# Bidirectional RWKV scan, banded attention and a routed mixture of experts

A Trainium2 kernel in Tile, and a series of changes to it. Each change is traced through the code, then its result is given.

The kernel normalises the input, splits it into float32r high and low parts, and projects it with TensorE. It then runs a 64-step chunked scan for both directions at once, with attention and expert stages after it. In the scan, `prep` builds per-tile operands for four heads at a time, `invert` solves the chunk triangles on VectorE and GpSimd, and `step` carries the state `St` through PSUM tiles. Direction `d` of head group `hh` lives on the partitions `half[d]`, so the two groups place the directions on opposite halves. The generator `dense` is interleaved with the scan as filler work. Tile derives the semaphores and slot waits from the tile accesses.

## The inputs

The reference program's inputs, by name, type and shape:

~~~text
x: float32 [1, 2048, 1024]
positions: int32 [1, 2048]
norm1_g: float32 [1, 1024]
w_in: float32 [1, 1024, 6144]
mu_prev: float32 [1, 1792]
mu_next: float32 [1, 1792]
w_decay0: float32 [1, 2, 512]
w_decay_up: float32 [1, 2, 64, 512]
a_gate0: float32 [1, 2, 512]
a_gate_up: float32 [1, 2, 64, 512]
g_up: float32 [1, 128, 512]
k_k: float32 [1, 512]
k_a: float32 [1, 512]
r_k: float32 [1, 8, 64]
gn_w: float32 [1, 512]
gn_b: float32 [1, 512]
w_rwkv_out: float32 [1, 512, 1024]
q_norm_g: float32 [1, 64]
k_norm_g: float32 [1, 64]
w_attn_out: float32 [1, 256, 1024]
b_merge: float32 [1, 2, 1024]
w_out: float32 [1, 1024, 1024]
norm2_g: float32 [1, 1024]
w_router_group: float32 [1, 1024, 4]
b_router_group: float32 [1, 4]
w_router_expert: float32 [1, 1024, 32]
b_router_expert: float32 [1, 32]
w_gate: float32 [1, 32, 1024, 512]
w_up: float32 [1, 32, 1024, 512]
w_down: float32 [1, 32, 512, 1024]
~~~

## The kernel

This version passes the check below. Parts that the changes do not touch are left out, as marked.

~~~python
import math
from contextlib import ExitStack
from itertools import chain
import concourse.bass as bass
import concourse.tile as tile
from concourse import mybir
from concourse._compat import with_exitstack
F32 = mybir.dt.float32
F32R = mybir.dt.float32r
I32 = mybir.dt.int32
U32 = mybir.dt.uint32
AF = mybir.ActivationFunctionType
OP = mybir.AluOpType
AX = mybir.AxisListType
PSUM = bass.MemoryType.PSUM
DRAM = bass.MemoryType.DRAM
T = 2048
D = 1024
KT = D // 128
NT = T // 128
H = 8
N = 64
HD = H * N
CH = 32
RC = 1792
AC = 2304
AH = 4
NE = 32
DE = 512
EPS = 1e-6
GN_EPS = 64e-5
CS = 11
FILL_PREP, FILL_FIRST, FILL_STEP, FILL_INV, FILL_LAST = 4, 6.5, (3.1, 3.1, 3.1), 6.5, 2.5
@with_exitstack
def hybrid_layer_kernel(ctx, tc, x, positions, norm1_g, w_in, mu_prev, mu_next, w_decay0, w_decay_up, a_gate0,
# ... lines 36 to 39 left out
    V, S, G, PE = nc.vector, nc.scalar, nc.gpsimd, nc.tensor
    ctx.enter_context(nc.allow_low_precision("float32r parts of an exact float32 split"))
    counter = [0]
    def mk(pool, shape, dt, tag=None, **kw):
        counter[0] += 1
        return pool.tile(shape, dt, tag=tag or f"u{counter[0]}", name=f"{tag or 'u'}_{counter[0]}", **kw)
    def pool(name, bufs=1, space=None, stack=None, **kw):
        if space is not None:
            kw["space"] = space
        return (stack or ctx).enter_context(tc.tile_pool(name=name, bufs=bufs, **kw))
    dram = pool("dram", space=DRAM)
    def scratch(name, shape, dt=F32):
        return mk(dram, shape, dt, tag=name)
    xf = x.rearrange("b (i p) d -> (b i) p d", p=128)
    xq = x[0].rearrange("(q m j) d -> q j m d", q=4, j=4)
    winT = w_in[0].rearrange("(k p) c -> p k c", p=128)
    hT_d = scratch("hT_d", [4, 128, 4, 2, 2, 512], F32R)
    rkk_d = scratch("rkk_d", [12, 128, T])
    v_d = scratch("v_d", [T, HD])
# ... lines 59 to 64 left out
    inv_d = scratch("inv_d", [H, T])
    bon_d = scratch("bon_d", [2, H, T])
    cst = pool("cst")
    ident = mk(cst, [128, 128], F32, "ident")
# ... lines 69 to 72 left out
    P = mk(sxp, [128, 72], F32, "prmT")
    DP = mk(sxp, [128, 64], F32, "drv")
# ... lines 75 to 78 left out
    def rsqrt(pl, y, v, shape, tag):
        t = mk(pl, shape, F32, tag)
        V.tensor_scalar(y.bitcast(I32), v.bitcast(I32), 1, None, op0=OP.logical_shift_right)
        V.tensor_scalar(y.bitcast(I32), y.bitcast(I32), -1, 0x5F3759DF, op0=OP.mult, op1=OP.add)
        for _ in range(3):
            V.tensor_tensor(t, y, y, op=OP.mult)
            V.scalar_tensor_tensor(t, t, -0.5, v, op0=OP.mult, op1=OP.mult)
            V.scalar_tensor_tensor(y, t, 1.5, y, op0=OP.add, op1=OP.mult)
    hp2 = pool("hp2", 1, None, stS, side="right")
    wp2 = pool("wp2", 1, None, stS, side="right")
    NRAW, NWH = 2, 5
# ... lines 90 to 92 left out
    def by_residue(ap):
        return ap.rearrange("p (j m) -> p j m", j=4)
    def natural(ap):
        return ap.rearrange("p (m j) -> p j m", j=4)
    def quarter(pl, tag, **kw):
        return [mk(pl, [128, 2, 2, 512], F32R, tag + (str(a) if not kw else ""), **kw) for a in range(4)]
    def columns(c, a):
        raw = mk(wp2, [128, KT // 2, 128], F32, "raw2", bufs=NRAW)
        (nc.sync if c % 2 else nc.scalar).dma_start(raw, winT[:, 4 * a:4 * a + 4, c * 128:(c + 1) * 128])
        wh = mk(wp2, [128, 2, KT // 2, 128], F32R, "wh2", bufs=NWH)
        S.activation(wh[:, 0], raw, AF.Copy)
        V.tensor_tensor(wh[:, 1], raw, wh[:, 0], op=OP.subtract)
        return wh
    def parameters(pl):
        prow = mk(pl, [72, 128], F32, "prow", bufs=1)
        r0 = 0
        for ap, n in ((mu_prev[0].rearrange("(c p) -> c p", p=128), 14),
                      (mu_next[0].rearrange("(c p) -> c p", p=128), 14),
                      (w_decay0[0].rearrange("d (c p) -> (d c) p", p=128), 8),
                      (a_gate0[0].rearrange("d (c p) -> (d c) p", p=128), 8),
                      (k_k[0].rearrange("(c p) -> c p", p=128), 4),
                      (k_a[0].rearrange("(c p) -> c p", p=128), 4),
# ... lines 115 to 128 left out
    with ExitStack() as st:
        ps1 = pool("ps1", 2, PSUM, st)
        ps2 = pool("ps2", 2, PSUM, st)
        hp = pool("hT", 1, None, st)
        hq = [quarter(hp2, "hk", bufs=4) if q == 0 else quarter(hp, f"hq{q}") for q in range(3)]
        hk0 = hq[0]
        upu = pool("upu", 1, None, st)
        s0 = ExitStack()
        xa = pool("xa", 4, None, s0)
        with ExitStack() as s1:
# ... lines 139 to 144 left out
            for f in range(2):
                pg = mk(ps1, [128, 512], F32, "tp")
                PE.matmul(pg, grow[:, D:], grow[:, f * 512:(f + 1) * 512], start=True, stop=True)
                V.tensor_copy(g1[:, f * 512:(f + 1) * 512], pg)
            for i2 in range(NT // 2):
                q, j0 = i2 // 2, i2 % 2 * 2
                if i2 == 6:
                    s0.close()
                    hq.append(quarter(pool("hT3", 1, None, st), "hq3"))
                if i2 == 1:
                    parameters(xp)
# ... lines 156 to 169 left out
                for k2 in range(KT // 2):
                    pt = mk(ps1, [128, 2, 256], F32, "tp")
                    for kk in range(2):
                        for j in range(2):
                            k = 2 * k2 + kk
                            PE.transpose(pt[:, kk, j * 128:(j + 1) * 128], xt[:, j, k * 128:(k + 1) * 128], ident)
                    hv = hq[q][k2][:, :, :, j0 * 128:j0 * 128 + 256]
                    S.activation(hv[:, :, 0], pt, AF.Copy)
                    V.tensor_tensor(hv[:, :, 1], pt, hv[:, :, 0], op=OP.subtract)
        with ExitStack() as s1:
# ... lines 180 to 214 left out
        def normalise(pr):
            for i4 in range(4):
                ts_ = slice(i4 * 512, (i4 + 1) * 512)
                kr = mk(up, [128, 512], F32, "vs", bufs=2)
                nc.sync.dma_start(kr, rkk_d[4 + pr, :, ts_])
                ib = mk(up, [128, 512], F32, "vs", bufs=2)
                for e in range(2):
                    nc.scalar.dma_start(ib[e * 64:(e + 1) * 64],
                                        inv_d[2 * pr + e:2 * pr + e + 1, ts_].to_broadcast([64, 512]))
                V.scalar_tensor_tensor(kr, ib, P[:, 44 + pr:45 + pr], kr, op0=OP.mult, op1=OP.mult)
                nc.sync.dma_start(rkk_d[8 + pr, :, ts_], kr)
        for n_, c in enumerate([4, 5, 6, 7, 12, 13, 0, 1, 2, 3, 8, 9, 10, 11]):
            whs = [columns(c, a) for a in range(2)] if n_ else first
            u = mk(upu, [128, T + 2], F32, "u", bufs=2)
            V.memset(u[:, 0:1], 0.0)
            V.memset(u[:, T + 1:T + 2], 0.0)
            for q in range(4):
                pp = mk(ps2, [128, 512], F32, "pp", bufs=3)
                n = 0
                for k in range(KT):
                    for a, b in ((0, 0), (0, 1), (1, 0)):
                        PE.matmul(pp, whs[k // 4][:, a, k % 4], hq[q][k // 2][:, k % 2, b], start=n == 0,
                                  stop=n == 3 * KT - 1)
                        n += 1
                S.activation(natural(u[:, 1 + q * 512:1 + (q + 1) * 512]), by_residue(pp), AF.Copy)
            dst = sx if c == 12 else mk(up, [128, T], F32, "m")
            S.activation(dst, u[:, 1:T + 1], AF.Copy, scale=DP[:, c:c + 1])
            V.scalar_tensor_tensor(dst, u[:, 0:T], P[:, c:c + 1], dst, op0=OP.mult, op1=OP.add)
            V.scalar_tensor_tensor(dst, u[:, 2:T + 2], P[:, 14 + c:15 + c], dst, op0=OP.mult, op1=OP.add)
            if c < 8:
                nc.sync.dma_start(rkk_d[c], dst)
            if 4 <= c < 8:
                pr = c - 4
                S.activation(u[:, 0:T], dst, AF.Square, scale=P[:, 44 + pr:45 + pr])
                for i in range(NT):
                    o = ssq[:, :128].rearrange("p (h i) -> p h i", h=H)[:, 2 * pr:2 * pr + 2, i]
                    PE.matmul(o, u[:, i * 128:(i + 1) * 128], blk, start=True, stop=True)
            elif 8 <= c < 12:
                for i4 in range(4):
# ... lines 254 to 257 left out
                    vs = mk(up, [128, 512], F32, "vs", bufs=2)
                    S.activation(vs, pt, AF.Copy)
                    nc.sync.dma_start(v_d.rearrange("(i p) f -> p i f", p=128)[:, i4 * 4:i4 * 4 + 4,
                                                                              (c - 8) * 128:(c - 7) * 128],
                                      vs.rearrange("p (i f) -> p i f", i=4))
            elif c == 12:
                S.activation(sx[0:64], sx[0:64], AF.Tanh)
            elif c == 13:
                S.activation(dst, dst, AF.Tanh, scale=0.5)
                V.tensor_scalar(dst, dst, 0.5, 0.5, op0=OP.mult, op1=OP.add)
                nc.sync.dma_start(sg_d, dst)
            if c == 7:
                sv = mk(up, [128, 128], F32, "sv")
                V.tensor_scalar(sv, ssq[:, :128], 1e-24, None, op0=OP.max)
                iv = mk(up, [128, 128], F32, "iv")
                rsqrt(up, iv, sv, [128, 128], "rk")
                pt = mk(ps1, [128, 512], F32, "tp")
                PE.transpose(pt[:, :128], iv, ident)
                ivT = mk(up, [128, 128], F32, "ivT")
                V.tensor_copy(ivT, pt[:, :128])
                nc.sync.dma_start(inv_d.rearrange("h (i p) -> (h i) p", p=128), ivT)
            if 1 <= n_ <= 4:
                for a in range(4):
                    G.dma_start(hT_d[n_ - 1, :, a], hq[n_ - 1][a])
            if 5 <= n_ <= 8:
                normalise(n_ - 5)
    NC = T // CH
    stB = ctx.enter_context(ExitStack())
    sc = pool("scan", 1, None, stB)
    wk = pool("wk", 1, None, stB)
    WC = mk(sc, [128, NC, H], F32, "WC")
    qrow = mk(wk, [40, 128], F32, "Zs")
    for d in range(2):
        ds_ = slice(d * 64, d * 64 + 64)
        for e in range(2):
            es = slice(e * 4, e * 4 + 4)
            nc.sync.dma_start(qrow[e * 4:e * 4 + 4, ds_], w_decay0[0, d ^ e].rearrange("(h n) -> h n", n=N)[es])
            nc.sync.dma_start(qrow[8 + e * 4:12 + e * 4, ds_], a_gate0[0, d ^ e].rearrange("(h n) -> h n", n=N)[es])
        nc.sync.dma_start(qrow[16:24, ds_], k_a[0].rearrange("(h n) -> h n", n=N))
        nc.sync.dma_start(qrow[24:32, ds_], k_a[0].rearrange("(h n) -> h n", n=N))
        nc.sync.dma_start(qrow[32:40, ds_], r_k[0])
    Q = mk(sc, [128, 40], F32, "Q")
    upw = mk(sc, [128, 2, HD], F32, "upw")
    nc.sync.dma_start(upw[0:64], w_decay_up[0].rearrange("d p c -> p d c"))
    nc.sync.dma_start(upw[64:128], a_gate_up[0].rearrange("d p c -> p d c"))
    msk = mk(sc, [128, 2, 64], F32, "msk")
    V.memset(msk, 1.0)
    for d in range(2):
        sg = -1 if d == 0 else 1
        for r in range(2):
            blk32 = msk[0:32, d, r * 32:(r + 1) * 32]
            G.affine_select(blk32, blk32, pattern=[[-sg, 32]], compare_op=OP.is_ge, fill=0.0, base=r - 1,
                            channel_multiplier=sg)
    for p in range(1, 4):
        V.tensor_copy(msk[p * 32:(p + 1) * 32], msk[0:32])
    rst = mk(sc, [128, 512], F32, "rst")
    V.memset(rst, 1.0)
    V.memset(rst[:, 0:512:CH], 0.0)
    dirc = mk(sc, [128, 2, 3], F32, "dirc")
    CDEC = -0.5 * math.exp(-0.5)
    for e in range(2):
        for d in range(2):
            for c, vals in enumerate(((CDEC, -CDEC), (0.0, -1.0), (-1.0, 0.0))):
                V.memset(dirc[(d ^ e) * 64:(d ^ e) * 64 + 64, e, c:c + 1], vals[d])
    psA = pool("psA", 1, PSUM, stB)
    pq = mk(psA, [128, 512], F32, "pre", bufs=2)
    PE.transpose(pq[:, :40], qrow, ident[:40, :40])
    V.tensor_scalar(Q[:, 0:16], pq[:, 0:16], 0.5, None, op0=OP.mult)
    V.tensor_scalar(Q[:, 16:24], pq[:, 16:24], -0.5, 1.0, op0=OP.mult, op1=OP.add)
# ... lines 327 to 332 left out
    AR, BT, UV = {}, {}, {}
    MR = [mk(sc, [128, 3, 2, H, 64], F32, f"M{d}") for d in range(2)]
    rkk = rkk_d.rearrange("(w a) (e n) t -> n w a e t", w=3, e=2)
    fl = "p a b -> p (a b)"
    def load_v(i):
        uv = UV[i] = mk(sc, [128, 4, HD], F32, "uv", bufs=2)
        vc = v_d.rearrange("(c s) f -> c s f", s=CH)
        for j in range(4 * i, 4 * i + 4):
            for d, c in enumerate((j, NC - 1 - j)):
                p = c % 2 * 64
                nc.sync.dma_start(uv[p + 32:p + 64, j % 4], vc[c])
    def add_v(i, d):
        uv, M = UV[i], MR[d][:, i % 3]
        pa = mk(psA, [128, 2, H // 2, N], F32, "pre", bufs=2)
        for s in range(4):
            c = s if d == 0 else 3 - s
            for h in range(H):
                p, o = c % 2 * 64, c % 2 * 64 + h % 2 * 32
                PE.matmul(pa[o:o + 32, s // 2, h // 2], M[p + 32:p + 64, c // 2, h, 0:CH],
                          uv[p + 32:p + 64, s, h * N:(h + 1) * N], start=True, stop=True)
        for p in range(2):
            s = p if d == 0 else 1 - p
            for e in range(2):
                o = p * 64 + e * 32
                S.activation(uv[p * 64:p * 64 + 32, s::2].rearrange("p s (h e n) -> p s h e n", e=2, n=N)[:, :, :, e],
                             pa[o:o + 32], AF.Copy)
    def prep(i, hh):
        ti = (i, NT - 1 - i)
        dec, mA, mB = (dirc[:, hh, c:c + 1] for c in range(3))
        half = [slice((d ^ hh) * 64, (d ^ hh) * 64 + 64) for d in range(2)]
        tk = [slice(t * 128, (t + 1) * 128) for t in ti]
        ld = mk(wk, [128, 3, 4, 128], F32, "ld", bufs=1)
        for d in range(2):
            for w in range(3):
                nc.sync.dma_start(ld[half[d], w].rearrange("n (a e) t -> n a e t", e=2),
                                  rkk[:, w, 2 * hh:2 * hh + 2, :, tk[d]])
        r, k, kk = (ld[:, w] for w in range(3))
        t = [mk(wk, [128, 4, 128], F32, f"t{m}") for m in range(2)]
        for m in range(2):
            z = mk(psA, [128, 4, 128], F32, "pre", bufs=2)
            for h4 in range(4):
                h = hh * 4 + h4
                for d in range(2):
                    PE.matmul(z[half[d], h4], upw[m * 64:(m + 1) * 64, d, h * 64:(h + 1) * 64],
                              sx[m * 64:(m + 1) * 64, tk[d]], start=True, stop=True)
            for h4 in range(4):
                o = 8 * m + hh * 4 + h4
                S.activation(t[m][:, h4], z[:, h4], AF.Tanh, scale=0.5, bias=Q[:, o:o + 1])
            yield
        lw, ta = t
        V.tensor_scalar(lw, lw, 1.0, dec, op0=OP.add, op1=OP.mult)
        cs = mk(wk, [128, 4, 128], F32, "cs")
        V.tensor_tensor_scan(cs.rearrange(fl), rst, lw.rearrange(fl), 0.0, op0=OP.mult, op1=OP.add)
        wa = mk(wk, [128, 4, 128], F32, "wa")
        V.scalar_tensor_tensor(wa, lw, mB, cs, op0=OP.mult, op1=OP.add)
        S.activation(wa, wa, AF.Exp)
        V.scalar_tensor_tensor(lw, lw, mA, cs, op0=OP.mult, op1=OP.add)
        wi = mk(wk, [128, 4, 128], F32, "wi")
        S.activation(wi, lw, AF.Exp, scale=-1.0)
        S.activation(lw, lw, AF.Exp)
        hs = slice(hh * 4, hh * 4 + 4)
        S.activation(WC[half[0], 4 * i:4 * i + 4, hs].rearrange("p c h -> p h c"), cs[half[0], :, CH - 1::CH], AF.Exp)
        for c in range(4):
            j = 4 * i + 2 - c
            if j >= 0:
                S.activation(WC[half[1], j, hs], cs[half[1], :, c * CH + CH - 1], AF.Exp, scale=-1.0)
        yield
        kf = mk(wk, [128, 4, 128], F32, "cs")
        for h4 in range(4):
            h = hh * 4 + h4
            S.activation(kf[:, h4], ta[:, h4], AF.Identity, scale=Q[:, 24 + h:25 + h], bias=Q[:, 16 + h:17 + h])
        V.tensor_scalar(ta, ta, 1.0, -0.5, op0=OP.add, op1=OP.mult)
        V.tensor_tensor(kf, kf, k, op=OP.mult)
        ar = AR[i, hh] = mk(sc, [128, 4, 4, 64], F32, "ar", bufs=6)
        bt = BT[i, hh] = mk(sc, [128, 2, 4, 128], F32, "bt", bufs=6)
        bk = mk(wk, [128, 4, 4, 64], F32, "bk")
        def q4(ap):
            return ap.rearrange("p a (c t) -> p a c t", t=CH)
        V.tensor_tensor(bk[:, :, :, CH:], q4(kf), q4(wi), op=OP.mult)
        G.tensor_tensor(kf, kf, r, op=OP.mult)
        G.tensor_tensor(ta, ta, kk, op=OP.mult)
        V.tensor_tensor(bk[:, :, :, :CH], q4(ta), q4(wi), op=OP.mult)
        V.tensor_tensor(ar[:, :, :, :CH], q4(kk), q4(wa), op=OP.mult)
        V.tensor_tensor(ar[:, :, :, CH:], q4(r), q4(lw), op=OP.mult)
        yield
        for cp in range(2):
            pt = mk(psA, [128, 4, 128], F32, "pre", bufs=2)
            for h4 in range(4):
                PE.transpose(pt[:, h4], bk[:, h4, 2 * cp:2 * cp + 2].rearrange("p c x -> p (c x)"), ident)
            S.activation(bt[:, cp], pt, AF.Copy)
        yield
        pm = [mk(psA, [128, 2, 4, 64], F32, "pre", bufs=2) for _ in range(2)]
        for cp in range(2):
            for h4 in range(4):
                for p in range(2):
                    c = 2 * cp + p
                    for d in range(2):
                        PE.matmul(pm[d][p * 64:(p + 1) * 64, cp, h4], bk[half[d], h4, c], ar[half[d], h4, c], start=True,
                                  stop=True)
        for d in range(2):
            V.tensor_tensor(MR[d][:, i % 3, :, hs], pm[d], msk[:, d, None, None, :].to_broadcast([128, 2, 4, 64]),
                            op=OP.mult)
            if d == 0:
                yield
        yield
        pb = mk(psA, [128, 4, 128], F32, "pre", bufs=2)
        for h4 in range(4):
            PE.matmul(pb[h4 * 32:(h4 + 1) * 32, 0], rkb[:, hh * 4 + h4], kf[:, h4], start=True, stop=True)
        bs = mk(wk, [128, 128], F32, "bs")
        S.activation(bs, pb[:, 0], AF.Copy)
        for d in range(2):
            nc.sync.dma_start(bon_d[d, hs, tk[d]], bs[d ^ hh:128:32])
    def invert(jj):
        X = mk(wk, [128, CH, CH], F32, "bk")
        views = []
        lo, hi = sorted(((2 * jj) % 3, (2 * jj + 1) % 3))
        for d in range(2):
            M = MR[d][:, lo:hi + 1:hi - lo].rearrange("p i c h x -> p i (c h) x")
            for p in range(2):
                g = (2 * d + p) * 32
                src = M[p * 64:p * 64 + 32, :, :, 0:CH].rearrange("p i q t -> p t i q")
                xv = X[g:g + 32] if d == 1 else X[g:g + 32].rearrange("p x y -> p y x")
                xv = xv.rearrange("p t (i q) -> p t i q", i=2)
                V.transpose(xv, src)
                views.append((src, xv))
        L = mk(wk, [128, CH - CS, CH], F32, "ld", bufs=1)
        S.activation(L, X[:, CS:], AF.Copy)
        V.memset(X.rearrange("p a b -> p (a b)")[:, 0:CH * CH:CH + 1], 1.0)
        tmps = [mk(wk, [128, 512], F32, tag) for tag in ("Zs", "Ys")]
        for m in range(1, CH - 1):
            a = CH - 1 - m
            for eng, tmp, c0, c1 in ((V, tmps[0], 0, min(CS, m)), (G, tmps[1], CS, m)):
                n = c1 - c0
                if n <= 0:
                    continue
                col = X[:, m:m + 1, m + 1:] if m < CS or c0 else L[:, m - CS:m - CS + 1, m + 1:]
                tv = tmp[:, :n * a].rearrange("p (n a) -> p n a", a=a)
                eng.tensor_tensor(tv, col.to_broadcast([128, n, a]), X[:, c0:c1, m:m + 1].to_broadcast([128, n, a]),
                                  op=OP.mult)
                eng.tensor_tensor(X[:, c0:c1, m + 1:], X[:, c0:c1, m + 1:], tv, op=OP.add)
            if m % 5 == 0:
                yield
        for src, xv in views:
            V.transpose(src, xv)
    St = mk(sc, [128, H, 64], F32, "St", bufs=2)
    V.memset(St, 0.0)
    def step(j, between):
        nonlocal St
        last = j == NC - 1
        i = j // 4
        if j:
            V.tensor_tensor(St, St, WC[:, j - 1, :, None].to_broadcast([128, H, 64]), op=OP.mult)
        ZY = mk(psA, [128, 2, 8, 64], F32, "ZY")[:, :, 0:4]
        SU = mk(psA, [128, 2, 2, 4, 64], F32, "SU")
        Up = [SU[:, d, 1] for d in range(2)]
        cc = (j, NC - 1 - j)
        info = []
        for d, c in enumerate(cc):
            info.append((d, c % 4, (c % 2) * 64, c // 2 % 2, MR[d][:, i % 3]))
        sides = [(h, (slice((n[0] ^ e) * 64, (n[0] ^ e) * 64 + 64), *n)) for g in range(4) for e in range(2)
                 for h in (4 * e + g,) for n in info]
        uv = UV[i][:, j % 4]
        for h, (ds_, d, c4, b, qc, M) in sides if j else ():
            PE.matmul(ZY[b:b + 64, h // 4, h % 4], AR[i, h // 4][ds_, h % 4, c4], St[ds_, h], start=h % 4 == 0, stop=False,
                      skip_group_check=True)
        Zs = mk(wk, [128, 512], F32, "Zs")
        if j:
            V.tensor_tensor(Zs.rearrange("p (e f) -> p e f", e=2), ZY.rearrange("p e h n -> p e (h n)"),
                            uv.rearrange("p (e f) -> p e f", e=2), op=OP.add)
        else:
            V.tensor_copy(Zs, uv)
        between(0)
        for h in range(H):
            o = slice(h * 64, h * 64 + 64)
            for d, c4, b, qc, M in info:
                PE.matmul(Up[d][b + h % 2 * 32:b + h % 2 * 32 + 32, h // 2], M[b:b + 32, qc, h, 0:CH], Zs[b:b + 32, o],
                          start=True, stop=True)
        for d, c4, b, qc, M in info:
            uh = uv[b:b + 32].rearrange("p (h e n) -> p h e n", e=2, n=N)
            for e in range(2):
                if d == 0:
                    V.tensor_copy(uh[:, :, e], Up[d][b + e * 32:b + e * 32 + 32])
                else:
                    S.activation(uh[:, :, e], Up[d][b + e * 32:b + e * 32 + 32], AF.Copy)
        between(1)
        if not last:
            for h, (ds_, d, c4, b, qc, M) in sides:
                o = slice(h * 64, h * 64 + 64)
                PE.matmul(SU[ds_, h // 4, 0, h % 4], BT[i, h // 4][b:b + 64, qc, h % 4, ds_], uv[b:b + 64, o], start=True,
                          stop=True)
            Sn = mk(sc, [128, H, 64], F32, "St", bufs=2)
            V.tensor_tensor(Sn.rearrange("p (e h) i -> p e (h i)", e=2), SU[:, :, 0].rearrange("p e h i -> p e (h i)"),
                            St.rearrange("p (e h) i -> p e (h i)", e=2), op=OP.add)
            St = Sn
        for h in range(H):
            o = slice(h * 64, h * 64 + 64)
            for d, c4, b, qc, M in info:
                PE.matmul(ZY[b + 32:b + 64, h // 4, h % 4], M[b:b + 64, qc, h, CH:], uv[b:b + 64, o],
                          start=j + h % 4 == 0, stop=True, skip_group_check=True)
        Ys = mk(wk, [128, 512], F32, "Ys")
        if j:
            S.activation(Ys.rearrange("p (e f) -> p e f", e=2), ZY.rearrange("p e h n -> p e (h n)"), AF.Copy)
        for d, c4, b, *_ in info:
            if j == 0:
                S.activation(Ys[b + 32:b + 64].rearrange("p (e f) -> p e f", e=2),
                             ZY[b + 32:b + 64].rearrange("p e h n -> p e (h n)"), AF.Copy)
            nc.sync.dma_start(y_d[d, cc[d] * CH:(cc[d] + 1) * CH], Ys[b + 32:b + 64])
        between(2)
    ap = pool("ap", 2, None, stB)
    psD = pool("psD", 2, PSUM, stB)
    gq = mk(ap, [128, 2, N], F32, "gq", bufs=1)
    for w, gn in enumerate((q_norm_g, k_norm_g)):
        nc.sync.dma_start(gq[:, w], gn[0:1, :].to_broadcast([128, N]))
    V.tensor_scalar(gq[:, 0], gq[:, 0], N ** -0.5, None, op0=OP.mult)
    winh = w_in[0].rearrange("(a k p) c -> a p k c", a=4, p=128)
    def store(g, q, w, qs):
        cs_ = slice(w * 256, w * 256 + 256)
        if g == 0:
            nc.sync.dma_start(qkv_d[0].rearrange("(q m j) f -> q m j f", q=4, j=4)[q, :, :, cs_], qs)
        elif g == 1:
            nc.sync.dma_start(qkv_d[1].rearrange("(j q m) f -> q m j f", q=4, j=4)[q, :, :, cs_], qs)
        else:
            v5 = qkv_d[2].rearrange("(e j q p) f -> q e p j f", q=4, e=4, j=4)
            for e in range(4):
                nc.sync.dma_start(v5[q, e, :, :, cs_], qs[e::4])
    def lhs(j, tl, k, part):
        return tl[k // 2][:, k % 2, part, 128 * j:128 * j + 128]
    def panel_piece(c0, a):
        raw = mk(wp2, [128, 2, 256], F32, "raw2", bufs=NRAW)
        nc.sync.dma_start(raw, winh[a, :, :, c0:c0 + 256])
        wh = mk(wp2, [128, 2, 2, 256], F32R, "wh2", bufs=NWH)
        S.activation(wh[:, 0], raw, AF.Copy)
        V.tensor_tensor(wh[:, 1], raw, wh[:, 0], op=OP.subtract)
        return wh
    def finish(g, q, w, qs):
        if w < 2:
            q16 = qs.rearrange("p j (h n) -> p (j h) n", n=N)
            sv = mk(ap, [128, 16], F32, "sv2")
            for i8 in (slice(0, 8), slice(8, 16)):
                sq = mk(ap, [128, 8, N], F32, "sq", bufs=1)
                S.activation(sq, q16[:, i8], AF.Square)
# ... lines 574 to 590 left out
    PASS = ((0, 0), (0, 1), (1, 0))
    def dense():
# ... lines 593 to 597 left out
        for n, (q, g, w, c0) in enumerate(todo):
# ... lines 599 to 606 left out
            for u, (e, k) in enumerate(order):
# ... lines 608 to 610 left out
                if g < 3:
                    for j in range(2):
                        for m, (a, b) in enumerate(PASS):
                            PE.matmul(pp[e][:, j * 256:(j + 1) * 256], lhs(2 * e + j, hk, k, a), wk_[:, b],
                                      start=k + j + m == 0, stop=k + j + m == KT + 2, skip_group_check=True)
                else:
                    for m, (a, b) in enumerate(PASS):
                        PE.matmul(pp[e], wk_[:, a, e * 128:e * 128 + 128], hk[k // 2][:, k % 2, b],
                                  start=k + m == 0, stop=k + m == KT + 1)
                if k == KT - 1:
                    if g < 3:
                        S.activation(qs[:, 2 * e:2 * e + 2], pp[e].rearrange("p (j c) -> p j c", j=2), AF.Copy)
                        if e:
                            finish(g, q, w, qs)
                    else:
                        gs = mk(ap, [128, 512], F32, "gs", bufs=1)
                        ct = 2 * w + e
                        S.activation(natural(gs), by_residue(pp[e]), AF.Tanh, scale=0.5, bias=DP[:, 38 + ct:39 + ct])
                        nc.sync.dma_start(g_d[ct, :, q * 512:(q + 1) * 512], gs)
                if last and u % 4 == 3 and q < 3:
                    a = u // 4
                    hk[a] = mk(hp2, [128, 2, 2, 512], F32R, "hk", bufs=4)
                    nc.sync.dma_start(hk[a].bitcast(F32), hT_d[q + 1, :, a].bitcast(F32))
                if u in free and n + 1 < len(todo):
                    nxt.append(panel_piece(todo[n + 1][3], free[u]))
                yield
            wt = nxt
    dn = dense()
    owed = [0]
    def fill(n):
        owed[0] += n
        while owed[0] >= 1:
            owed[0] -= 1
            next(dn, None)
    def mixed(gens, n):
        for g in gens:
            for _ in g:
                fill(n)
            fill(n)
# ... lines 650 to 661 left out
            def between(n):
                next(side, None)
                fill(FILL_STEP[n] if more else FILL_LAST)
# ... lines 665 to 680 left out
    REST = [32 if s == 0 else 0 if s % 2 == 0 else 64 if s < 8 else 32 for s in range(NE)]
    CAP = 128 + max(REST)
    NB = 32
    rt = pool("route", 1)
    OVS = mk(rt, [128, 2, NT], F32, "OVS")
    IDX1 = mk(rt, [128, NE], I32, "IDX1")
    IDX2 = mk(rt, [64, NE], I32, "IDX2")
    RK = mk(rt, [128, 2, NT], F32, "RK")
    EID = mk(rt, [128, 2, NT], F32, "EID")
# ... lines 690 to 696 left out
    TOK = mk(rt, [128, NT], F32, "TOK")
    TW = mk(rt, [128, 2, NT, 2], F32, "TW")
    BE = mk(rt, [1, NB], I32, "BE")
    NOV = mk(rt, [1, 1], I32, "NOV")
    EOF = mk(rt, [1, NE], I32, "EOF")
    rnk = mk(rt, [2 * NE, 1], F32, "rnk")
    io = mk(rt, [128, CAP], F32, "io")
    G.iota(io, pattern=[[1, CAP]], base=0, channel_multiplier=0, allow_small_or_imprecise_dtypes=True)
    G.iota(TOK, pattern=[[128, NT]], base=0, channel_multiplier=1, allow_small_or_imprecise_dtypes=True)
    tri = mk(rt, [128, 128], F32, "tri")
    V.memset(tri, 1.0)
# ... lines 708 to 740 left out
    for g in (2, 1, 0):
# ... lines 742 to 745 left out
        for i0 in range(0, NT, nb):
            first, end = (max(i0 - 1, 0), min(i0 + nb + 1, NT)) if g == 0 else (i0, i0 + nb)
            QK = mk(at, [128, 4, 512], F32, "QK", bufs=2)
            for i in range(first, end):
# ... lines 750 to 753 left out
                for c in range(own, 4):
                    PE.transpose(pt[:, c], raw[:, c * 128:(c + 1) * 128], ident)
                S.activation(QK[:, own:, (i - first) * 128:(i - first + 1) * 128], pt[:, own:], AF.Copy)
            for i in range(i0, i0 + nb):
                lo = i // n_sub * n_sub
                hi = lo + n_sub
                m = 1 if i == lo else 2 if i == hi - 1 else 0
                li = i - first
                own = slice(li * 128, li * 128 + 128)
                bA, bC = 2 * li - (i > lo), 2 * li + 1 + (i < hi - 1)
                v0 = mk(at, [128, 256], F32, "v0", bufs=4)
# ... lines 765 to 770 left out
                for e in range(2):
                    es = slice(e * 64, e * 64 + 64)
                    pS = mk(psC, [128, 2, 256], F32, "s")
                    for a in range(2):
                        qT = QK[es, a, own]
                        kT = QK[es, 2 + a].rearrange("p (b s) -> p b s", s=64)
                        if g < 2:
                            PE.matmul(pS[:, a, 0:128].rearrange("p (b s) -> p b s", s=64), qT, kT[:, bA:bC + 1:bC - bA],
                                      start=True, stop=True)
                        PE.matmul(pS[:, a, 128:256], qT, QK[es, 2 + a, own], start=True, stop=True)
                    V.tensor_tensor(sm[:, e, :, c0:], pS[:, :, c0:],
                                    band[:, m, None, c0:].to_broadcast([128, 2, 256 - c0]), op=OP.add)
                ob = mk(at, [128, 264], F32, "ob", bufs=3)
                V.tensor_reduce(ob[:, 256:260].rearrange("p (a e) -> p e a", e=2), sm[:, :, :, c0:], axis=AX.X,
                                op=OP.max, negate=True)
                for h in range(4):
                    S.activation(sm[:, h % 2, h // 2, c0:], sm[:, h % 2, h // 2, c0:], AF.Exp,
                                 bias=ob[:, 256 + h:257 + h], accum_out=ob[:, 260 + h:261 + h])
                parts = []
                for n in range(c0 // 128, 2):
# ... lines 791 to 794 left out
                    if n and g < 2:
                        S.activation(tb, pb, AF.Copy)
                    else:
                        V.tensor_copy(tb, pb)
                    parts.append((tb, v0 if n else v1))
                po = mk(psC, [128, 4, N], F32, "po")
                for h in range(4):
                    for n, (tb, vt) in enumerate(parts):
                        PE.matmul(po[:, h], tb[:, h], vt[:, h * N:(h + 1) * N], start=h + n == 0,
                                  stop=h == 3 and n == len(parts) - 1, skip_group_check=True)
                S.activation(ob[:, 0:256], po.rearrange("p h n -> p (h n)"), AF.Copy)
                dst = (o_d[0].rearrange("(i m) f -> i m f", m=128)[i],
                       o_d[1].rearrange("(b m r) f -> r b m f", r=4, m=128)[i // 4, i % 4],
# ... lines 808 to 822 left out
    def split_T(dst, src, nk, ps, tag):
        for k in range(nk):
            pt = mk(ps, [128, 256], F32, tag)
            for j in range(2):
                PE.transpose(pt[:, j * 128:(j + 1) * 128], src[:, j, k * 128:(k + 1) * 128], ident)
            S.activation(dst[:, k, 0], pt, AF.Copy)
            V.tensor_tensor(dst[:, k, 1], pt, dst[:, k, 0], op=OP.subtract)
    def rwkv(q, ps, tag):
# ... lines 831 to 872 left out
    YT, OT = {}, {}
    for _ in rwkv(0, psC, "tq"):
        pass
    def weights(name, ap, kt):
        res = []
        for k in range(kt):
            raw = mk(at, [128, D], F32, "wst")
            nc.sync.dma_start(raw, ap[k * 128:(k + 1) * 128])
            wh = mk(w5, [128, 2, D], F32R, f"{name}{k}")
            S.activation(wh[:, 0], raw, AF.Copy)
            V.tensor_tensor(wh[:, 1], raw, wh[:, 0], op=OP.subtract)
            res.append(wh)
        return res
# ... lines 886 to 891 left out
    def onehot(val, n, tag):
        mx = mk(y5, [128, 2], F32, tag + "m")
        V.tensor_reduce(mx, val, axis=AX.X, op=OP.max)
        oh = mk(y5, [128, 2, n], F32, tag + "o")
        V.tensor_tensor(oh, val, mx[:, :, None].to_broadcast([128, 2, n]), op=OP.is_equal)
        V.tensor_tensor(oh, oh, desc[:, None, 0:n].to_broadcast([128, 2, n]), op=OP.mult)
        m2 = mk(y5, [128, 2], F32, tag + "x")
        V.tensor_reduce(m2, oh, axis=AX.X, op=OP.max)
        V.tensor_tensor(oh, oh, m2[:, :, None].to_broadcast([128, 2, n]), op=OP.is_equal)
        return mx, oh
    def route(q, LG):
# ... lines 903 to 928 left out
        OH = mk(y5, [128, 3, 2, 4, 8], F32, "OH")
# ... lines 930 to 949 left out
        for k in range(2):
            OW = mk(y5, [128, 2, 2, NE], F32, "OW")
# ... lines 952 to 1004 left out
    def residual(xr, mT, f):
        fs = slice(f * 512, f * 512 + 512)
        px = mk(psE, [128, 512], F32, "px")
        n = 0
        for k in range(KT):
            for a, b in PASS:
                PE.matmul(px, mT[:, k, a], wO[k][:, b, fs], start=n == 0, stop=n == 3 * KT - 1)
                n += 1
        V.scalar_tensor_tensor(xr[:, fs], px, 0.5, xr[:, fs], op0=OP.mult, op1=OP.add)
    def norm2(i, xr):
        nc.sync.dma_start(x2_d[i * 128:(i + 1) * 128], xr)
        h2 = mk(y5, [128, D], F32, "h2")
        s2 = mk(y5, [128, 1], F32, "s2")
        S.activation(h2, xr, AF.Square, accum_out=s2)
        V.tensor_scalar(s2, s2, 1.0 / D, EPS, op0=OP.mult, op1=OP.add)
        r2 = mk(y5, [128, 1], F32, "r2")
        rsqrt(y5, r2, s2, [128, 1], "rt2")
        V.scalar_tensor_tensor(h2, xr, r2, g2, op0=OP.mult, op1=OP.mult)
        nc.sync.dma_start(h2_d[i * 128:(i + 1) * 128], h2)
        return h2
# ... lines 1025 to 1039 left out
    def tail(q, LG, h2):
        yield from logits(h2, LG[:, 1])
        yield
        yield from route(q, LG)
# ... lines 1044 to 1046 left out
    for q in range(8):
# ... lines 1048 to 1053 left out
        LG = mk(y5, [128, 2, 36], F32, "LG", bufs=2)
# ... lines 1055 to 1106 left out
    def expert(e):
        return slice(e, e + 1) if isinstance(e, int) else bass.ds(e, 1)
    def piece(wsrc, e, a, kt, c, eng=V):
        raw = mk(rw, [128, kt, c], F32, "raw")
        nc.sync.dma_start(raw, wsrc[0, expert(e)].rearrange("o (a k p) c -> a p (o k) c", a=2, p=128)[a])
        wh = mk(sw, [128, 2, kt, c], F32R, "wh")
        for k in range(0, kt, kt // 2):
            ks = slice(k, k + kt // 2)
            S.activation(wh[:, 0, ks], raw[:, ks], AF.Copy)
            eng.tensor_tensor(wh[:, 1, ks], raw[:, ks], wh[:, 0, ks], op=OP.subtract)
        return raw, wh
    def load_gu(e, eng=V):
        return [piece(w, e, a, 4, 512, eng) for a in range(2) for w in (w_gate, w_up)]
    def load_dn(e):
        return [piece(w_down, e, a, 2, 1024) for a in range(2)]
    wgu = load_gu(0, G)
    def overflow_list():
# ... lines 1124 to 1157 left out
        CP = mk(xw, [128, 2, NT], F32, "CP")
# ... lines 1159 to 1168 left out
    def add_rows(src, idx):
        G.indirect_dma_start(out=x2_d, out_offset=bass.IndirectOffsetOnAxis(ap=idx, axis=0), in_=src, in_offset=None,
                             bounds_check=T - 1, oob_is_err=False, compute_op=OP.add)
    def overflow(j, pl, pp):
        pi = mk(pp, [128, 2], F32, "tx", bufs=2)
        for i in range(NT):
            for k in range(2):
                rr = mk(pl, [128, 128], F32, "orr", bufs=3)
                V.tensor_scalar(rr, io[:, 0:128], j[:, k, i:i + 1], None, op0=OP.is_equal)
                PE.matmul(pi, rr, TW[:, k, i], start=i + k == 0, stop=i + k == NT)
        ix = mk(pl, [128, 1], I32, "oix")
        V.tensor_scalar(ix, pi[:, 0:1], float(T), None, op0=OP.add)
        wv = mk(pl, [128, 1], F32, "owv")
        V.tensor_copy(wv, pi[:, 1:2])
        return ix, wv
# ... lines 1184 to 1186 left out
        def rows(ix, n, tag):
            xg = mk(xw, [n, D], F32, tag, bufs=2)
            G.indirect_dma_start(out=xg, out_offset=None, in_=h2_d,
                                 in_offset=bass.IndirectOffsetOnAxis(ap=ix, axis=0))
            return xg
        def gather(e):
            n = REST[e]
            return rows(IDX1[:, e:e + 1], 128, "xg"), rows(IDX2[0:n, e:e + 1], n, "xg2") if n else None
        def turn(xg):
            xT = mk(xw, [128, 2, KT, 128], F32R, "xT")
            for a in range(2):
                pt = mk(psX, [128, 4, 128], F32, "tx", bufs=2)
                for k in range(4):
                    PE.transpose(pt[:, k], xg[:, (4 * a + k) * 128:(4 * a + k + 1) * 128], ident)
                S.activation(xT[:, 0, 4 * a:4 * a + 4], pt, AF.Copy)
                V.tensor_tensor(xT[:, 1, 4 * a:4 * a + 4], pt, xT[:, 0, 4 * a:4 * a + 4], op=OP.subtract)
            return xT
        def turn2(xg2):
            n = xg2.shape[0]
            pt = mk(psX, [128, KT, n], F32, "tx", bufs=2)
            for k in range(KT):
                PE.transpose(pt[:, k], xg2[:, k * 128:(k + 1) * 128], ident[:n, :n])
            xT2 = mk(xw, [128, KT, n], F32, "xT2", bufs=2)
            S.activation(xT2, pt, AF.Copy)
            return xT2
# ... lines 1212 to 1295 left out
            def between():
                nonlocal xT2
                if e < NE - 1 and REST[e + 1]:
                    xT2 = turn2(gn[1])
# ... lines 1300 to 1362 left out
_INS = ['x', 'positions', 'norm1_g', 'w_in', 'mu_prev', 'mu_next', 'w_decay0', 'w_decay_up', 'a_gate0', 'a_gate_up',
# ... lines 1364 to 1366 left out
_OUTS = [((1, 2048, 1024), 'float32')]
def kernel(**inputs):
# ... lines 1369 to 1375 left out
    for name in _INS:
        a = _np.ascontiguousarray(inputs[name])
        arrays[f"in_{name}_dram"] = a
        args.append(nc.dram_tensor(f"in_{name}_dram", a.shape, _mybir.dt.from_np(a.dtype), kind="ExternalInput").ap())
    for i, (shape, dtype) in enumerate(_OUTS):
        dt = _mybir.dt.from_np(_np.dtype(dtype))
        args.append(nc.dram_tensor(f"out_{i}_dram", shape, dt, kind="ExternalOutput").ap())
# ... lines 1383 to 1387 left out
~~~

## The check

Each version is built for the chip and then run in the instruction-level simulator with its race detector on. The run must end, and the outputs must be finite and agree with the reference within bounds. A version can fail by a data race (a PSUM bank conflict among them), a semaphore race, a deadlock, NaN or inf, wrong values, a read of memory that it has not written, or a refusal by the build. The simulator fills memory that was never written with NaN and refuses most reads of bytes that still belong to an earlier tile. Tile gives a tile its slot at its first write; tiles of one tag take their slots in the order in which the code first writes them, while other ready work may be reordered; a deadlock over slots is found when the kernel is built.

## Change 1, to the kernel above

~~~diff
--- before.py
+++ after.py
@@ -420,20 +420,17 @@
             for h4 in range(4):
                 PE.transpose(pt[:, h4], bk[:, h4, 2 * cp:2 * cp + 2].rearrange("p c x -> p (c x)"), ident)
             S.activation(bt[:, cp], pt, AF.Copy)
-        yield
-        pm = [mk(psA, [128, 2, 4, 64], F32, "pre", bufs=2) for _ in range(2)]
-        for cp in range(2):
-            for h4 in range(4):
-                for p in range(2):
-                    c = 2 * cp + p
-                    for d in range(2):
-                        PE.matmul(pm[d][p * 64:(p + 1) * 64, cp, h4], bk[half[d], h4, c], ar[half[d], h4, c], start=True,
-                                  stop=True)
         for d in range(2):
-            V.tensor_tensor(MR[d][:, i % 3, :, hs], pm[d], msk[:, d, None, None, :].to_broadcast([128, 2, 4, 64]),
+            yield
+            pm = mk(psA, [128, 2, 4, 64], F32, "pre", bufs=2)
+            for cp in range(2):
+                for h4 in range(4):
+                    for p in range(2):
+                        c = 2 * cp + p
+                        PE.matmul(pm[p * 64:(p + 1) * 64, cp, h4], bk[d * 64:(d + 1) * 64, h4, c],
+                                  ar[d * 64:(d + 1) * 64, h4, c], start=True, stop=True)
+            V.tensor_tensor(MR[d][:, i % 3, :, hs], pm, msk[:, d, None, None, :].to_broadcast([128, 2, 4, 64]),
                             op=OP.mult)
-            if d == 0:
-                yield
         yield
         pb = mk(psA, [128, 4, 128], F32, "pre", bufs=2)
         for h4 in range(4):
@@ -441,7 +438,7 @@
         bs = mk(wk, [128, 128], F32, "bs")
         S.activation(bs, pb[:, 0], AF.Copy)
         for d in range(2):
-            nc.sync.dma_start(bon_d[d, hs, tk[d]], bs[d ^ hh:128:32])
+            nc.sync.dma_start(bon_d[d, hs, tk[d]], bs[d:128:32])
     def invert(jj):
         X = mk(wk, [128, CH, CH], F32, "bk")
         views = []
~~~

The change computes `pm` as one "pre" tile per direction, takes the `bk` and `ar` operands from rows `d * 64:(d + 1) * 64` instead of `half[d]`, and stores the bonus from `bs[d:128:32]`. Two things are to be checked: whether those rows of `bk` and `ar` hold direction `d` for both values of `hh`, and whether rows `bs[d:128:32]` hold the bonus that belongs in `bon_d[d, hs]`.

`half[d]` starts at row `(d ^ hh) * 64`, and `prep` loads `ld[half[d], w]` from `tk[d]`. `bk` and `ar` are computed from these rows without moving partitions, so they carry direction `d` in `half[d]`. For `hh = 0` that equals `d * 64:(d + 1) * 64`. For `hh = 1`, direction 0 is in rows 64 to 127 and direction 1 in rows 0 to 63. The new matmuls for `d = 0` then multiply rows 0 to 63, which belong to tile `NT - 1 - i`. The product is masked by `msk[:, 0]` and stored in `MR[0][:, i % 3, :, hs]` for heads 4 to 7. `d = 1` makes the opposite swap.

`kf` has the same layout. The version it starts from picks row `d ^ hh` of each group of 32, the number of the half that holds direction `d`. For `hh = 1`, `bs[d:128:32]` picks the other half, so `bon_d[0, hs, tk[0]]` receives the bonus of tile `NT - 1 - i`.

With `NT = 16`, `i` never equals `NT - 1 - i`. Heads 4 to 7 of both directions are computed from the wrong tokens, out of rows that have all been written.

Verdict: it gives wrong values.

Result: the version gave wrong values.

~~~text
output 0 (1, 2048, 1024): relative error 1.139e+00 (under 2e-2 is asked for); farthest at (0, 503, 159): 14.21407699584961 for -17.56368064880371
~~~

## Change 2, to the kernel above

~~~diff
--- before.py
+++ after.py
@@ -482,9 +482,7 @@
         i = j // 4
         if j:
             V.tensor_tensor(St, St, WC[:, j - 1, :, None].to_broadcast([128, H, 64]), op=OP.mult)
-        ZY = mk(psA, [128, 2, 8, 64], F32, "ZY")[:, :, 0:4]
-        SU = mk(psA, [128, 2, 2, 4, 64], F32, "SU")
-        Up = [SU[:, d, 1] for d in range(2)]
+        ZY = mk(psA, [128, 512], F32, "ZY", bufs=2)
         cc = (j, NC - 1 - j)
         info = []
         for d, c in enumerate(cc):
@@ -493,15 +491,16 @@
                  for h in (4 * e + g,) for n in info]
         uv = UV[i][:, j % 4]
         for h, (ds_, d, c4, b, qc, M) in sides if j else ():
-            PE.matmul(ZY[b:b + 64, h // 4, h % 4], AR[i, h // 4][ds_, h % 4, c4], St[ds_, h], start=h % 4 == 0, stop=False,
+            o = slice(h * 64, h * 64 + 64)
+            PE.matmul(ZY[b:b + 64, o], AR[i, h // 4][ds_, h % 4, c4], St[ds_, h], start=h == 0, stop=False,
                       skip_group_check=True)
         Zs = mk(wk, [128, 512], F32, "Zs")
         if j:
-            V.tensor_tensor(Zs.rearrange("p (e f) -> p e f", e=2), ZY.rearrange("p e h n -> p e (h n)"),
-                            uv.rearrange("p (e f) -> p e f", e=2), op=OP.add)
+            V.tensor_tensor(Zs, ZY, uv, op=OP.add)
         else:
             V.tensor_copy(Zs, uv)
         between(0)
+        Up = [mk(psA, [128, H // 2, 64], F32, t) for t in ("Up", "Sp")]
         for h in range(H):
             o = slice(h * 64, h * 64 + 64)
             for d, c4, b, qc, M in info:
@@ -516,26 +515,24 @@
                     S.activation(uh[:, :, e], Up[d][b + e * 32:b + e * 32 + 32], AF.Copy)
         between(1)
         if not last:
+            Sp = mk(psA, [128, H, 64], F32, "Sp")
             for h, (ds_, d, c4, b, qc, M) in sides:
                 o = slice(h * 64, h * 64 + 64)
-                PE.matmul(SU[ds_, h // 4, 0, h % 4], BT[i, h // 4][b:b + 64, qc, h % 4, ds_], uv[b:b + 64, o], start=True,
-                          stop=True)
+                PE.matmul(Sp[ds_, h], BT[i, h // 4][b:b + 64, qc, h % 4, ds_], uv[b:b + 64, o], start=True, stop=True)
             Sn = mk(sc, [128, H, 64], F32, "St", bufs=2)
-            V.tensor_tensor(Sn.rearrange("p (e h) i -> p e (h i)", e=2), SU[:, :, 0].rearrange("p e h i -> p e (h i)"),
-                            St.rearrange("p (e h) i -> p e (h i)", e=2), op=OP.add)
+            V.tensor_tensor(Sn, Sp, St, op=OP.add)
             St = Sn
         for h in range(H):
             o = slice(h * 64, h * 64 + 64)
             for d, c4, b, qc, M in info:
-                PE.matmul(ZY[b + 32:b + 64, h // 4, h % 4], M[b:b + 64, qc, h, CH:], uv[b:b + 64, o],
-                          start=j + h % 4 == 0, stop=True, skip_group_check=True)
+                PE.matmul(ZY[b + 32:b + 64, o], M[b:b + 64, qc, h, CH:], uv[b:b + 64, o], start=j + h == 0, stop=True,
+                          skip_group_check=True)
         Ys = mk(wk, [128, 512], F32, "Ys")
         if j:
-            S.activation(Ys.rearrange("p (e f) -> p e f", e=2), ZY.rearrange("p e h n -> p e (h n)"), AF.Copy)
+            S.activation(Ys, ZY, AF.Copy)
         for d, c4, b, *_ in info:
             if j == 0:
-                S.activation(Ys[b + 32:b + 64].rearrange("p (e f) -> p e f", e=2),
-                             ZY[b + 32:b + 64].rearrange("p e h n -> p e (h n)"), AF.Copy)
+                S.activation(Ys[b + 32:b + 64], ZY[b + 32:b + 64], AF.Copy)
             nc.sync.dma_start(y_d[d, cc[d] * CH:(cc[d] + 1) * CH], Ys[b + 32:b + 64])
         between(2)
     ap = pool("ap", 2, None, stB)
~~~

The change makes `ZY` a one-bank tile with two buffers, replaces `SU` with tiles tagged "Up" and "Sp", and flattens the operands that use them. Two things are to be checked: whether each `start` on `ZY` clears written bits only before any head's sum in that bank and quadrant is begun, and whether the single "Sp" slot is free of `Up[1]` when `Sp` is first written.

`sides` yields heads 0, 4, 1, 5 and so on, each for both directions. The `h == 0` matmuls come first and cover rows `b:b + 64` with `b` 0 and 64, so each quadrant's bits are cleared before any other head's sum begins. The later loop has `start` set only at `j = 0`, `h = 0`. The flags hold.

`Up[1]` takes the one "Sp" slot. Its readers are the two `S.activation` copies into `uh`, which precede the `Sp` matmuls in the code and need nothing from them, so the slot comes free.

`Sp` is `[128, H, 64]` in F32: 2 KiB, one bank. At `j = 0` the chunks are 0 and 63, so `b` is 0 for `d = 0` and 64 for `d = 1`. Head 0, `d = 1` writes `Sp[64:128, 0]` from operand rows 64 to 127. The next matmul, head 4, `d = 0`, writes `Sp[64:128, 4]` from rows 0 to 63, and its `uv` rows were already awaited. The Trainium skill's "PSUM — Partial Sum Buffer" states that two row tiles of one tiling mode writing one bank and quadrant at the same time, with nothing to order them, collide. `ZY` repeats this fault, but its `sides` loop is skipped at `j = 0`.

Verdict: it fails with a data race.

Result: the version failed with a data race.

~~~text
PsumBankConflict: PSUM bank conflict (core 0): PE WRITE(Sp_612_4999) and the earlier PE WRITE(Sp_612_4999) both use PSUM bank 5, partitions 64-95, and nothing orders them: the earlier instruction is PE instruction #2916 and engine PE is only synchronized with PE instructions through #2902. PSUM collision: two Tensor Engine matmuls from different row tiles (stationary operands at SBUF partitions 64 and 0, tiling mode 64x64) write the same PSUM bank quadrant (partitions 64-127 and 64-127) without ordering. The PE array runs different row tiles of one tiling mode concurrently; on trn2 this is NRT error 1004 (PSUM_COLLISION) at 4 or more fp32 columns per matmul and silently wrong sums at 1-2 columns. Order the two with a semaphore wait, or put them on different banks. (neuron-cc's scheduler fences such pairs, in a pass concourse does not run; Tile serializes the accesses to each PSUM bank.)
[cut]
~~~

## Change 3, to the kernel above

~~~diff
--- before.py
+++ after.py
@@ -276,9 +276,9 @@
                 ivT = mk(up, [128, 128], F32, "ivT")
                 V.tensor_copy(ivT, pt[:, :128])
                 nc.sync.dma_start(inv_d.rearrange("h (i p) -> (h i) p", p=128), ivT)
-            if 1 <= n_ <= 4:
+            if 2 <= n_ <= 4:
                 for a in range(4):
-                    G.dma_start(hT_d[n_ - 1, :, a], hq[n_ - 1][a])
+                    nc.sync.dma_start(hT_d[n_ - 2, :, a].bitcast(F32), hq[n_ - 1][a].bitcast(F32))
             if 5 <= n_ <= 8:
                 normalise(n_ - 5)
     NC = T // CH
@@ -289,10 +289,8 @@
     qrow = mk(wk, [40, 128], F32, "Zs")
     for d in range(2):
         ds_ = slice(d * 64, d * 64 + 64)
-        for e in range(2):
-            es = slice(e * 4, e * 4 + 4)
-            nc.sync.dma_start(qrow[e * 4:e * 4 + 4, ds_], w_decay0[0, d ^ e].rearrange("(h n) -> h n", n=N)[es])
-            nc.sync.dma_start(qrow[8 + e * 4:12 + e * 4, ds_], a_gate0[0, d ^ e].rearrange("(h n) -> h n", n=N)[es])
+        nc.sync.dma_start(qrow[0:8, ds_], w_decay0[0, d].rearrange("(h n) -> h n", n=N))
+        nc.sync.dma_start(qrow[8:16, ds_], a_gate0[0, d].rearrange("(h n) -> h n", n=N))
         nc.sync.dma_start(qrow[16:24, ds_], k_a[0].rearrange("(h n) -> h n", n=N))
         nc.sync.dma_start(qrow[24:32, ds_], k_a[0].rearrange("(h n) -> h n", n=N))
         nc.sync.dma_start(qrow[32:40, ds_], r_k[0])
~~~

The change writes `hq[1]` to `hq[3]` into `hT_d[0]` to `hT_d[2]` through `nc.sync`, and loads the decay and gate rows of `qrow` in direction order for all heads. Two things are to be checked: whether each `hT_d` index that `dense` reads holds the quarter it needs, and whether each half of `Q` matches the direction `prep` places there for both head groups.

The loop now writes for `n_` 2, 3 and 4: `hT_d[0]` from `hq[1]`, `hT_d[1]` from `hq[2]`, `hT_d[2]` from `hq[3]`. The F32 bitcast on both sides makes each a plain copy, which `nc.sync` can issue. `dense` is unchanged: under `q < 3` it loads `hT_d[q + 1, :, a]`, so it reads indices 1, 2 and 3. Index 1 holds quarter 2 and index 2 holds quarter 3, each one too late. Index 3 was filled by the printed write at `n_ = 4` in the version it starts from, and no printed line fills it now. At `q = 2` each of the four loads takes a whole slice of memory that was never written, which the simulator holds as NaN.

`qrow[0:8, ds_]` now has direction `d` in column half `d` for all eight heads, and the transpose puts it in row half `d` of `Q`. `prep` keeps direction `d` at `(d ^ hh) * 64`, so heads 4 to 7 take the other direction's decay and gate biases. This second fault runs earlier, but the bias enters `AF.Tanh`, whose result is bounded, so it leaves finite wrong values. The read of `hT_d[3]` is where NaN appears.

Verdict: it produces NaN or inf.

Result: the version produced NaN or inf.

~~~text
NonfiniteError: hT_d_1_57 has 262144 nan elements, 100%
~~~

## Change 4, to the kernel above

~~~diff
--- before.py
+++ after.py
@@ -391,11 +391,11 @@
         S.activation(wi, lw, AF.Exp, scale=-1.0)
         S.activation(lw, lw, AF.Exp)
         hs = slice(hh * 4, hh * 4 + 4)
-        S.activation(WC[half[0], 4 * i:4 * i + 4, hs].rearrange("p c h -> p h c"), cs[half[0], :, CH - 1::CH], AF.Exp)
+        S.activation(WC[0:64, 4 * i:4 * i + 4, hs].rearrange("p c h -> p h c"), cs[0:64, :, CH - 1::CH], AF.Exp)
         for c in range(4):
             j = 4 * i + 2 - c
             if j >= 0:
-                S.activation(WC[half[1], j, hs], cs[half[1], :, c * CH + CH - 1], AF.Exp, scale=-1.0)
+                S.activation(WC[64:128, j, hs], cs[64:128, :, c * CH + CH - 1], AF.Exp, scale=-1.0)
         yield
         kf = mk(wk, [128, 4, 128], F32, "cs")
         for h4 in range(4):
~~~

The change writes `WC` from `cs` with fixed partition ranges, `0:64` for the first activation and `64:128` for the loop, in place of `half[0]` and `half[1]`. Two things are to be checked: whether those rows of `cs` hold directions 0 and 1 respectively for both values of `hh`, and whether `WC[:, j - 1]` in `step` matches the direction of `St` on every partition and head.

For `hh = 0`, `half[0]` is rows 0 to 63 and the text is equivalent. For `hh = 1`, `half[0]` is rows 64 to 127, so `cs[0:64]` holds direction 1. `dirc` gives those rows `-CDEC`, about +0.303, so `lw` lies between 0 and 0.607 and the 32-term sum is positive. The first activation takes `AF.Exp` of it without a sign. Rows 64 to 127 hold direction 0, whose sum is negative, and the loop applies `scale=-1.0`. Both results exceed 1 where a decay below 1 belongs.

In `step`, `sides` puts head 4 to 7 state of direction 1 in `St[0:64]`, so `WC[:, j - 1]` comes from the matching direction on every partition. For heads 4 to 7 its sign and its chunk index, `4 * i + c` against `4 * i + 2 - c`, are those of the other direction.

A tanh of 0 gives 32 * 0.303 = 9.7 per chunk, a factor of about 1.6e4. Ten such factors pass fp32's 3.4e38, and `St` is multiplied 63 times. At that rate `St` for heads 4 to 7 overflows during the scan, and the `ZY` matmuls read it as `St[ds_, h]`.

Verdict: it produces NaN or inf.

Result: the version produced NaN or inf.

~~~text
NonfiniteError: St_976_8571 has 56 nonfinite elements, 1.3671875%
~~~
